# A change to a kernel

A Trainium2 kernel in Tile. Each change is traced through the code before it is run; then its result is given, and at the end why.

## The inputs

From the reference program:

~~~python
D_MODEL = 1024
BATCH = 1
SEQ = 256
DEPTH = 2
MLA_HEADS = 8
MLA_NOPE_DIM = 64
MLA_ROPE_DIM = 32
MLA_V_DIM = 64
MLA_Q_LORA = 256
MLA_KV_LORA = 128
ROPE_THETA = 10000.0
FOX_HEADS = 8
FOX_HEAD_DIM = 64
Q_BLOCK = 128
D_FF = 3584
N_EXPERTS = 8
TOP_K = 2
RMS_EPS = 1e-6
MLA_WIDTH = MLA_HEADS * MLA_V_DIM
FOX_WIDTH = FOX_HEADS * FOX_HEAD_DIM
MLA_QK_DIM = MLA_NOPE_DIM + MLA_ROPE_DIM
IN_WIDTHS = (MLA_Q_LORA, MLA_KV_LORA, MLA_ROPE_DIM, FOX_WIDTH, FOX_WIDTH, FOX_WIDTH, FOX_HEADS, D_MODEL, D_MODEL)
IN_COLS = sum(IN_WIDTHS)
N_DENSE = (DEPTH + 1) // 2
N_MOE = DEPTH // 2
kernel_name = "hybrid_mla_fox_gated_moe_adaln"
_drawn_inputs = setup_inputs
def setup_inputs(seed: int = 0) -> dict:
    key = jax.random.key(seed)
    ks = iter(jax.random.split(key, 40))
    def nrm(shape, scale):
        return jax.random.normal(next(ks), shape, jnp.float32) * scale
    def gain(shape):
        return 1.0 + nrm(shape, 0.02)
    x = nrm((BATCH, SEQ, D_MODEL), 1.0)
    c = nrm((BATCH, D_MODEL), 1.0)
    offsets = jax.random.randint(next(ks), (BATCH, 1), 0, 2048, dtype=jnp.int32)
    positions = offsets + jnp.arange(SEQ, dtype=jnp.int32)[None, :]
    return {
        "x": x,
        "c": c,
        "positions": positions,
        "ada_w": nrm((DEPTH, 2, D_MODEL, 3 * D_MODEL), 0.5 * D_MODEL ** -0.5),
        "ada_b": nrm((DEPTH, 2, 3 * D_MODEL), 0.02),
        "norm_mix_g": gain((DEPTH, D_MODEL)),
        "norm_ffn_g": gain((DEPTH, D_MODEL)),
        "w_in": nrm((DEPTH, D_MODEL, IN_COLS), D_MODEL ** -0.5),
        "b_forget": jax.random.uniform(next(ks), (DEPTH, FOX_HEADS), jnp.float32, 1.0, 4.0),
        "q_norm_g": gain((DEPTH, MLA_Q_LORA)),
        "w_uq": nrm((DEPTH, MLA_Q_LORA, MLA_HEADS * MLA_QK_DIM), MLA_Q_LORA ** -0.5),
        "kv_norm_g": gain((DEPTH, MLA_KV_LORA)),
        "w_ukv": nrm((DEPTH, MLA_KV_LORA, MLA_HEADS * (MLA_NOPE_DIM + MLA_V_DIM)), MLA_KV_LORA ** -0.5),
        "w_branch_mla": nrm((DEPTH, MLA_WIDTH, D_MODEL), MLA_WIDTH ** -0.5),
        "w_branch_fox": nrm((DEPTH, FOX_WIDTH, D_MODEL), FOX_WIDTH ** -0.5),
        "w_out": nrm((DEPTH, D_MODEL, D_MODEL), D_MODEL ** -0.5),
        "dense_w_gate": nrm((N_DENSE, D_MODEL, D_FF), D_MODEL ** -0.5),
        "dense_w_up": nrm((N_DENSE, D_MODEL, D_FF), D_MODEL ** -0.5),
        "dense_w_down": nrm((N_DENSE, D_FF, D_MODEL), D_FF ** -0.5),
        "moe_w_router": nrm((N_MOE, D_MODEL, N_EXPERTS), D_MODEL ** -0.5),
        "moe_w_gate": nrm((N_MOE, N_EXPERTS, D_MODEL, D_FF), D_MODEL ** -0.5),
        "moe_w_up": nrm((N_MOE, N_EXPERTS, D_MODEL, D_FF), D_MODEL ** -0.5),
        "moe_w_down": nrm((N_MOE, N_EXPERTS, D_FF, D_MODEL), D_FF ** -0.5),
        "final_norm_g": gain((D_MODEL,)),
    }
def setup_inputs(seed=0):
    import zlib
    import numpy as np
    out = dict(_drawn_inputs(seed))
    spreads = {}
    factors = {'norm_mix_g': 8.0,
     'norm_ffn_g': 3.563,
     'q_norm_g': 8.0,
     'kv_norm_g': 8.0,
     'final_norm_g': 2.908}
    for name, (base, spread) in spreads.items():
        noise = np.random.default_rng([zlib.crc32(name.encode()), seed]).standard_normal(out[name].shape)
        drawn = base * np.exp(spread * noise) if base else spread * noise
        out[name] = __import__('jax').numpy.asarray(drawn.astype(out[name].dtype))
    for name, factor in factors.items():
        out[name] = (out[name] * factor).astype(out[name].dtype)
    return out
~~~

## The kernel

This version passes the check below. Parts that the changes do not touch are left out, as marked.

~~~python
from contextlib import ExitStack, contextmanager
import concourse.bass as bass
import concourse.tile as tile
from concourse import mybir
from concourse._compat import with_exitstack
F32 = mybir.dt.float32
F32R = mybir.dt.float32r
BF16 = mybir.dt.bfloat16
I32 = mybir.dt.int32
AF = mybir.ActivationFunctionType
OP = mybir.AluOpType
AX = mybir.AxisListType
P = 128
D = 1024
KT = D // P
S = 256
NT = S // P
DEPTH = 2
H = 8
HD = 64
FF = 3584
NE = 8
EPS = 1e-6
NEG = -1e30
TWO_PI = 6.283185307179586
INV_FREQ = [1.0, 0.5623413324356079, 0.3162277638912201, 0.17782793939113617,
# ... lines 27 to 32 left out
MAGIC = 12582912.0
RAW_BUFS = 4
RAWX_BUFS = 7
GK = 3
FA = 1
PLACES = [["a", "b", "c", 0, 2, 4], [8, 10]]
GK0 = 3
WB = 8
WC = 0
MD = (2, 5)
LT = 3
HL_BUFS = 3
DBG = None
def dbg(name, ap):
    if DBG is not None:
        DBG(name, ap)
class Unit:
    def __init__(self, parts, zero=None):
        self.parts = parts
        self.zero = zero
class Work:
    def __init__(self, fn):
        self.fn = fn
# ... lines 56 to 64 left out
):
    nc = tc.nc
    PSUM = bass.MemoryType.PSUM
    cst = ctx.enter_context(tc.tile_pool(name="cst", bufs=1))
    wp = ctx.enter_context(tc.tile_pool(name="wp", bufs=1))
    sm = ctx.enter_context(tc.tile_pool(name="sm", bufs=2))
    ps = ctx.enter_context(tc.tile_pool(name="ps", bufs=1, space=PSUM))
    dr = ctx.enter_context(tc.tile_pool(name="dr", bufs=1, space=bass.MemoryType.DRAM))
    def pA():
        return ps.tile([P, 512], F32, tag="A", name="pA", bufs=4)
    def pB():
        return ps.tile([P, 512], F32, tag="B", name="pB", bufs=4)
# ... lines 77 to 80 left out
    ts = nc.vector.tensor_scalar
    ENG = mybir.EngineType
    NOSYNC = mybir.DependencyInfo(mybir.DependencyClass.NoSync, mybir.DependencyReason.DATA)
    @contextmanager
    def in_order(*engines):
        had = {i.name for i in nc.cur_bb.bb.instructions}
        yield
        last = {}
        for i in nc.cur_bb.bb.instructions:
            if i.name in had or i.engine not in engines:
                continue
            if i.engine in last:
                tc.add_manual_dep(i, last[i.engine].name, NOSYNC, reason="in_order")
            last[i.engine] = i
    def bcast_rows(ap, n):
        return bass.AP(tensor=ap.tensor, offset=ap.offset, ap=[[0, P]] + [list(d) for d in ap.ap][-n:])
    class Stream:
        def __init__(self):
            self.chunks = []
            self.items = []
            self.nd = 0
            self.ni = 0
            self.out = []
            self.popped = 0
            self.deferred = []
            self.slots = [(wp, "raw", RAW_BUFS)] * RAW_BUFS
            self.turn = 0
            self.held = []
            self.gates = []
        def chunk(self, loads, items):
            ch = {"loads": loads, "tile": None}
            self.chunks.append(ch)
            for k, it in enumerate(items):
                self.items.append((ch, it, k == len(items) - 1))
        def dma(self):
            if self.nd >= len(self.chunks):
                return
            ch = self.chunks[self.nd]
            self.nd += 1
            pool, tag, bufs = self.slots[self.turn % len(self.slots)]
            self.turn += 1
            t = pool.tile([P, 2048], F32, tag=tag, name="raw", bufs=bufs)
            ch["tile"] = t
            for dst, src in ch["loads"]:
                nc.sync.dma_start(dst(t), src)
        def prime(self):
            for _ in range(RAW_BUFS):
                self.dma()
        def widen(self, pool, n):
            k = self.turn % len(self.slots)
            self.slots = [(pool, "rawx", n)] * n + self.slots[k:] + self.slots[:k]
            self.turn = 0
            for _ in range(n):
                self.dma()
        def step(self, after=None):
            with ExitStack() as order:
                for ins in self.gates if after is None else after:
                    order.enter_context(tc.issue_after(ins))
                rest = self.step_()
            if after is not None:
                return rest
            with ExitStack() as order:
                for ins in self.gates:
                    order.enter_context(tc.issue_after(ins))
                rest()
        def step_(self):
# ... lines 147 to 151 left out
            else:
                hi = wp.tile([P, 2048], F32R, tag="hi", name="hi", bufs=HL_BUFS)
                lo = wp.tile([P, 2048], F32R, tag="lo", name="lo", bufs=HL_BUFS)
                if it.zero is not None:
                    nc.gpsimd.memset(it.zero(hi).bitcast(F32), 0.0)
                    nc.gpsimd.memset(it.zero(lo).bitcast(F32), 0.0)
                for dst, src in it.parts:
                    act(dst(hi), src(raw), AF.Copy)
                self.out.append((hi, lo))
            def rest():
                if not isinstance(it, Work):
                    for dst, src in it.parts:
                        tt(dst(lo), src(raw), dst(hi), op=OP.subtract)
                if last:
                    self.dma()
            return rest
        def run_deferred(self, force=False):
            rest = []
            for n, fn in self.deferred:
                if force or n <= 0:
                    fn()
                else:
                    rest.append((n - 1, fn))
            self.deferred = rest
        def defer(self, n, fn):
            self.deferred.append((n, fn))
        def hold(self, a, take, prod):
            self.held.append([a, take, None, prod])
        def late_pe(self):
            for h in self.held:
                h[2] = pA()
                h[3](h[2], h[0])
        def late_dve(self):
            for a, take, p, _ in self.held:
                take(p)
            self.held = []
        def pop(self):
            self.run_deferred()
            self.popped += 1
            while len(self.out) < self.popped + HL_BUFS - 1 and self.ni < len(self.items):
                self.step()
            return self.out[self.popped - 1]
    W = Stream()
    full = lambda n=2048: (lambda t: t[:, :n])
    grid = lambda n, k=KT, a=0, b=None: (
        lambda t: t[:, :k * n].rearrange("p (k f) -> p k f", f=n)[:, :, a:n if b is None else b])
    rows = lambda w: w.rearrange("(k p) f -> p k f", p=P)
    def chunk_ws(w, a, n=256):
        W.chunk([(grid(n, w.shape[0] // P), rows(w[:, a:a + n]))], [Unit([(full(w.shape[0] // P * n),) * 2])])
    def chunk_wm(w, a):
        for h in range(2):
            W.chunk([(grid(512, 4), rows(w[512 * h:512 * h + 512, a:a + 512]))], [Unit([(full(),) * 2])])
    def chunk_rows(w, r):
        for h in range(2):
            W.chunk([(grid(D, 2), rows(w[r + 256 * h:r + 256 * h + 256, :]))], [Unit([(full(),) * 2])])
    def chunk_in_a(l):
        chunk_ws(w_in[l], 0)
        raw_a = lambda a, b: grid(160, KT, a, b)
        raw_f = lambda t: t[:, KT * 160:KT * 168].rearrange("p (k f) -> p k f", f=8)
        dst = lambda a, b: grid(256, KT, a, b)
        parts = [(dst(0, 128), raw_a(0, 128)), (dst(128, 136), raw_f),
                 (dst(160, 176), raw_a(144, 160)), (dst(176, 192), raw_a(128, 144)),
                 (dst(192, 224), raw_a(128, 160)), (dst(224, 256), raw_a(128, 160))]
        W.chunk([(raw_a(0, 160), rows(w_in[l][:, 256:416])), (raw_f, rows(w_in[l][:, 1952:1960]))],
                [Unit(parts, zero=dst(136, 160))])
    def chunk_lora(l):
        raw_q = lambda a, b: (lambda t: t[:, :1536].rearrange("p (k h f) -> p k h f", k=2, h=H)[:, :, :, a:b])
        dst = lambda a, b: (lambda t: t[:].rearrange("p (k h f) -> p k h f", k=2, h=H)[:, :, :, a:b])
        W.chunk([(grid(768, 2), rows(w_uq[l]))],
                [Unit([(dst(0, 96), raw_q(0, 96)), (dst(96, 112), raw_q(80, 96)), (dst(112, 128), raw_q(64, 80))])])
        W.chunk([(full(1024), w_ukv[l])],
                [Unit([(lambda t, b=b: t[:, b * 512:b * 512 + 512].rearrange("p (h f) -> p h f", f=HD),
                        grid(P, H, b * HD, b * HD + HD)) for b in range(2)])])
    def chunk_ada(l, i, j, fn):
        for h in range(2):
            W.chunk([(grid(512, 4), rows(ada_w[l, i][512 * h:512 * h + 512, j * 512:j * 512 + 512]))],
                    [Work(lambda raw, h=h: fn(raw, h))])
    xp = ctx.enter_context(tc.tile_pool(name="xp", bufs=1))
    pre_cm = tc.tile_pool(name="pre", bufs=1, reuse_waits="tile")
    pre = pre_cm.__enter__()
    ini_cm = tc.tile_pool(name="ini", bufs=1)
    ini = ini_cm.__enter__()
    xs = ini.tile([P, NT, D], F32, name="xs")
    prm = ini.tile([P, P], F32, name="prm")
    prm2 = ini.tile([6, P], F32, name="prm2")
    cr = ini.tile([8, P], F32, name="cr")
    nc.sync.dma_start(cr, c.rearrange("o (b p) -> (o b) p", p=P))
    nc.sync.dma_start(xs, x[0].rearrange("(t p) d -> p t d", p=P))
    jp = pre.tile([P, P], I32, name="jp")
    nc.gpsimd.iota(jp, pattern=[[1, P]], base=0, channel_multiplier=-1)
    nc.gpsimd.dma_start(prm[0:96, :], ada_b.rearrange("l i (b p) -> (l i b) p", p=P))
    nc.gpsimd.dma_start(prm[96:112, :], norm_mix_g.rearrange("l (b p) -> (l b) p", p=P))
    nc.gpsimd.dma_start(prm[112:128, :], norm_ffn_g.rearrange("l (b p) -> (l b) p", p=P))
    nc.gpsimd.dma_start(prm2[0:4, :], q_norm_g.rearrange("l (b p) -> (l b) p", p=P))
    nc.gpsimd.dma_start(prm2[4:6, :], kv_norm_g)
    bfc = cst.tile([8, DEPTH], F32, name="bfc")
    nc.gpsimd.dma_start(bfc, b_forget.rearrange("l h -> h l"))
    posi = pre.tile([P, S], I32, name="posi")
    nc.gpsimd.dma_start(posi, bcast_rows(positions[0], 1))
    ident = cst.tile([P, P], F32, name="ident")
    ts(ident, jp, 0.0, None, op0=OP.is_equal)
    ones = cst.tile([P, P], F32, name="ones")
    nc.vector.memset(ones, 1.0)
    epsc = cst.tile([P, 1], F32, name="epsc")
    nc.vector.memset(epsc, EPS)
    mask3 = pre.tile([P, 3 * P], F32, name="mask3")
    nc.vector.memset(mask3[:, P:2 * P], 0.0)
    ts(mask3[:, 0:P], jp, 0.0, NEG, op0=OP.is_gt, op1=OP.mult)
    ts(mask3[:, 2 * P:], jp, 0.0, NEG, op0=OP.is_gt, op1=OP.mult)
    one8 = pre.tile([8, S], F32, name="one8")
    nc.vector.memset(one8, 1.0)
    invr = pre.tile([1, 8, 16], F32, name="invr")
    for j, v in enumerate(INV_FREQ):
        nc.gpsimd.memset(invr[:, :, j:j + 1], v)
    prmc = pre.tile([P, P], F32, name="prmc")
    prmc2 = pre.tile([P, 6], F32, name="prmc2")
    pt = pA()
    nc.tensor.transpose(pt[:, 0:8], cr, ident[:8, :8])
    sc = cst.tile([P, KT], F32, name="sc")
    act(sc, pt[:, 0:8], AF.Silu)
    mod = [[cst.tile([P, 24], F32, name=f"mod{l}{i}") for i in range(2)] for l in range(DEPTH)]
    gsc = [[cst.tile([P, KT], F32, name=f"gsc{l}{i}") for i in range(2)] for l in range(DEPTH)]
    gate_b = {}
    accs = {}
    def ada_acc(raw, h):
        w3 = grid(512, 4)(raw)
        if h == 0:
            accs[0] = sm.tile([P, 512], F32, tag="acc", name="acc")
        a = accs[0]
        for k in range(4):
            s_ = sc[:, 4 * h + k:4 * h + k + 1]
            if h == 0 and k == 0:
                ts(a, w3[:, k, :], s_, None, op0=OP.mult)
            else:
                stt(a, w3[:, k, :], s_, a, op0=OP.mult, op1=OP.add)
        return a
    def ada_sum(p, a, start=True):
        for b in range(4):
            mm(p[:, b:b + 1], a[:, b * P:b * P + P], ones[:, 0:1], start=start and b == 0, stop=b == 3,
               skip_group_check=True)
    def ada_cols(l, i, j, a):
        p = pA()
        ada_sum(p, a)
        ada_take(l, i, j, p)
    def ada_take(l, i, j, p):
        s = slice(4 * j, 4 * j + 4)
        pb = 24 * (2 * l + i)
        tt(mod[l][i][:, s], p[:, 0:4], prmc[:, pb + 4 * j:pb + 4 * j + 4], op=OP.add)
        if j in (2, 3):
            g0 = (96 if i == 0 else 112) + 8 * l + 4 * (j - 2)
            stt(gsc[l][i][:, 4 * (j - 2):4 * (j - 2) + 4], mod[l][i][:, s], 1.0, prmc[:, g0:g0 + 4],
                op0=OP.add, op1=OP.mult)
    def ada_first(l, i, j):
        def fn(raw, h):
            if h == 0:
                ada_acc(raw, h)
                return
            p = pA()
            w3 = grid(512, 4)(raw)
            for k in range(4):
                mm(p, sc[:, 4 + k:5 + k].to_broadcast([P, P]), w3[:, k, :], start=(k == 0), stop=False)
            mm(p, ones, accs[0], start=False, stop=True)
            cols = sm.tile([P, 4], F32, tag="cols", name="cols")
            for b in range(4):
                junk = pre.tile([P, P], F32, tag="junk", name="junk", bufs=2)
                stt(junk, p[:, b * P:b * P + P], 1.0, ident, op0=OP.mult, op1=OP.mult, accum_out=cols[:, b:b + 1])
            ada_take(l, i, j, cols)
        return fn
    def ada_fn(l, i, j):
        def fn(raw, h):
            a = ada_acc(raw, h)
            if h == 1:
                W.defer(2, lambda: ada_cols(l, i, j, a))
        return fn
    def ada_bcast_fn(l, i, j):
        def fn(raw, h):
            a = ada_acc(raw, h)
            def take(p):
                o = (j - 4) * 512
                tt(gate_b["g"][:, o:o + 512], p, gate_b["b"][:, o:o + 512], op=OP.add)
            if h == 1:
                W.hold(a, take, lambda p, a_: mm(p, ones, a_, start=True, stop=True))
        return fn
    for j in (2, 0):
        chunk_ada(0, 0, j, ada_first(0, 0, j))
    for l in range(DEPTH):
        early = [(l, 0, 4), (l, 0, 5)]
        rest = [(l, 1, j) for j in (2, 3, 0, 1)]
        early = (early + rest if l == 0 else rest + early)[6 - len(PLACES[l]):]
        def some(place):
            for e, at in zip(early, PLACES[l]):
                if at == place:
                    chunk_ada(*e, ada_fn(*e))
# ... lines 345 to 368 left out
        if l == 0:
# ... lines 370 to 372 left out
            for i in range(14):
                chunk_ws(dense_w_gate[0], i * 256)
                chunk_ws(dense_w_up[0], i * 256)
                if extra and i >= FA:
                    e = extra.pop(0)
                    chunk_ada(*e, ada_fn(*e) if len(extra) > 1 else ada_bcast_fn(*e))
                if (i >= 2 and i % 2 == 0) or i == 13:
                    chunk_rows(dense_w_down[0], (i - 2) // 2 * 512 if i < 13 else 6 * 512)
    last = None
    for e in range(NE):
        for j in range(7):
            chunk_wm(moe_w_gate[0, e], j * 512)
            chunk_wm(moe_w_up[0, e], j * 512)
            if last is not None:
                chunk_rows(moe_w_down[0, last[0]], last[1] * 512)
            last = (e, j)
    chunk_rows(moe_w_down[0, last[0]], last[1] * 512)
    W.prime()
    trig = pre.tile([P, 3, S], F32, name="trig")
    sgn = pre.tile([P, 1], F32, name="sgn")
    nc.vector.memset(sgn, 1.0)
    nc.vector.memset(sgn[64:80], -1.0)
    nc.vector.memset(sgn[96:112], -1.0)
    pt = pB()
    mm(pt[:, 0:2], invr[:].rearrange("o a b -> o (a b)"), ones[0:1, 0:2], start=True, stop=True)
    invc = pre.tile([P, 1], F32, name="invc")
    nc.vector.tensor_copy(invc, pt[:, 0:1])
    def rope_tables(pool):
        ang = pool.tile([P, S], F32, tag="yh0", name="ang")
        kk = pool.tile([P, S], F32, tag="yl0", name="kk")
        nc.vector.tensor_copy(kk, posi)
        ts(ang, kk, invc, None, op0=OP.mult)
        ts(kk, ang, 1.0 / TWO_PI, None, op0=OP.mult)
        ts(kk, kk, MAGIC, None, op0=OP.add)
        ts(kk, kk, -MAGIC, None, op0=OP.add)
        for cc in (C1, C2, C3):
            stt(ang, kk, -cc, ang, op0=OP.mult, op1=OP.add)
        ts(ang, ang, 3.1415925, -3.1415925, op0=OP.min, op1=OP.max)
        act(kk, ang, AF.Sin, scale=0.5)
        act(trig[:, 2, :], ang, AF.Sin)
        tt(kk, kk, kk, op=OP.mult)
        ts(trig[:, 0, :], kk, -2.0, 1.0, op0=OP.mult, op1=OP.add)
        ts(trig[:, 1, :], trig[:, 2, :], sgn, None, op0=OP.mult)
        nc.vector.tensor_copy(trig[64:96, 2, :], trig[64:96, 0, :])
        nc.vector.tensor_copy(trig[96:128, 2, :], trig[96:128, 1, :])
    xT = xp.tile([P, KT, S], F32, tag="xT", name="xT")
    for g in range(4):
        p = pA()
        for kk_ in range(2):
            for t in range(NT):
                k = 2 * g + kk_
                nc.tensor.transpose(p[:, kk_ * S + t * P:kk_ * S + t * P + P], xs[:, t, k * P:k * P + P], ident)
        nc.scalar.copy(xT[:, 2 * g:2 * g + 2, :], p)
    pt = pA()
    nc.tensor.transpose(pt[:, 0:128], prm, ident)
    nc.tensor.transpose(pt[:, 128:134], prm2, ident[:6, :6])
    nc.scalar.copy(prmc, pt[:, 0:128])
    nc.scalar.copy(prmc2, pt[:, 128:134])
    ini_cm.__exit__(None, None, None)
    hl_cm = tc.tile_pool(name="hl", bufs=1, reuse_waits="tile")
    hl = hl_cm.__enter__()
    class Sums:
        def __init__(self, direct):
            self.direct = direct
            self.t = None
            self.rest = []
        def add(self, k):
            sq = sm.tile([P, S], F32, tag="sq", name="sq", bufs=3)
            self.sq_ins = act(sq, xT[:, k, :], AF.Square).ins
            if k in self.direct:
                if k == self.direct[-1] and self.t is not None and k - 1 in self.direct:
                    self.part(self.t, False, False)
                    self.t = None
                self.part(sq, k == self.direct[0], k == self.direct[-1] and self.t is None)
            elif self.t is None:
                self.t = sq
            else:
                n = pre.tile([P, S], F32, tag="ssum", name="ssum", bufs=2)
                nc.gpsimd.tensor_tensor(n, self.t, sq, op=OP.add)
                self.t = n
        def part(self, sq, first, last):
            if first:
                self.p = pB()
            for t in range(NT):
                mm(self.p[:, 2 * t:2 * t + 2], sq[:, t * P:t * P + P], ones[:, 0:2], start=first and t == 0,
                   stop=last and t == NT - 1, skip_group_check=True)
    def warm(n):
        if n:
            p = pB()
            for _ in range(n):
                mm(p[:, 0:P], ones, ones, start=True, stop=True)
    def norm_of(sums, between=None, cols=True, busy=WB):
        with in_order(ENG.PE):
            if sums.t is not None:
                sums.part(sums.t, not sums.direct, True)
            p = sums.p
            warm(busy)
        if between is not None:
            between()
        v = sm.tile([P, NT, 3], F32, tag="nv", name="nv")
        y = sm.tile([P, NT, 5], F32, tag="ny", name="ny")
        yi = sm.tile([P, NT], I32, tag="nyi", name="nyi")
        w = sm.tile([P, NT], F32, tag="nw", name="nw")
        with in_order(ENG.DVE):
            ts(v[:, :, 0], p[:, 0:4:2], 1.0 / D, EPS, op0=OP.mult, op1=OP.add)
            ts(yi, v[:, :, 0].bitcast(I32), 1, None, op0=OP.logical_shift_right)
            for n in (1, 2):
                ts(v[:, :, n], v[:, :, 0], 0.25 ** n, None, op0=OP.mult)
            ts(y[:, :, 0].bitcast(I32), yi, -1.0, float(0x5f3759df), op0=OP.mult, op1=OP.add)
            for n in range(3):
                for t in range(NT):
                    c = y[:, t, n:n + 1]
                    stt(w[:, t:t + 1], c, c, v[:, t, n:n + 1], op0=OP.mult, op1=OP.mult)
                if n == 2:
                    ts(y[:, :, 4], y[:, :, 2], -0.125, None, op0=OP.mult)
                for t in range(NT):
                    c = y[:, t, 2 * n:2 * n + 1] if n == 2 else y[:, t, n:n + 1]
                    ts(y[:, t, n + 1:n + 2], w[:, t:t + 1], -3.0, c, op0=OP.add, op1=OP.mult)
        y = y[:, :, 3]
        if cols:
            with in_order(ENG.PE):
                for t in range(NT):
                    mm(p[:, S + t * P:S + t * P + P], y[:, t:t + 1].to_broadcast([P, P]), ident, start=True, stop=True)
                warm(WC)
        return y, p[:, S:2 * S]
    def rms_of(pool, pss, spans):
        w = spans[-1][1]
        v = pool.tile([P, 512], F32, tag="t1", name="rmv", bufs=1)
        r = pool.tile([P, 512], F32, tag="t0", name="rms", bufs=1)
        y = sm.tile([P, 512], F32, tag="acc", name="rmy")
        for a, b, n in spans:
            act(v[:, a:b], pss[:, a:b], AF.Identity, bias=epsc, scale=1.0 / n)
        act(r[:, :w], v[:, :w], AF.Ln)
        act(r[:, :w], r[:, :w], AF.Exp, scale=-0.5)
# ... lines 507 to 510 left out
    def modulate(l, i, pss):
        _, r = norm_of(pss, W.late_pe) if isinstance(pss, Sums) else pss
        hh = hl.tile([P, KT, S], F32R, tag="hh", name="hh")
        hL = hl.tile([P, KT, S], F32R, tag="hl", name="hL")
        us = {}
        def first(k):
            us[k] = sm.tile([P, S], F32, tag="u", name="u", bufs=2)
            stt(us[k], xT[:, k, :], gsc[l][i][:, k:k + 1], r, op0=OP.mult, op1=OP.mult)
        with in_order(ENG.DVE, ENG.Activation):
            first(0)
            for k in range(KT):
                a = act(hh[:, k, :], us[k], AF.Identity, bias=mod[l][i][:, k:k + 1])
                if k + 1 < KT:
                    first(k + 1)
                v = stt(hL[:, k, :], us[k], mod[l][i][:, k:k + 1], hh[:, k, :], op0=OP.add, op1=OP.subtract)
                if k == (GK if l + i else GK0):
                    W.gates = [a.ins, v.ins]
        W.late_dve()
        return hh, hL
    def ws3(o, wh, wl, xh, xl, start, stop, **kw):
        mm(o, wh, xh, start=start, stop=False, **kw)
        mm(o, wh, xl, start=False, stop=False, **kw)
        mm(o, wl, xh, start=False, stop=stop, **kw)
    def wm3(o, wh, wl, xh, xl, start, stop):
        mm(o, xh, wh, start=start, stop=False)
        mm(o, xh, wl, start=False, stop=False)
        mm(o, xl, wh, start=False, stop=stop)
    def unit_ws(o, u, xh, xl, kts=KT, n=256, m0=0):
        h3 = u[0][:, :kts * n].rearrange("p (k f) -> p k f", f=n)
        l3 = u[1][:, :kts * n].rearrange("p (k f) -> p k f", f=n)
        for m in range(2):
            f = slice((m0 + m) * P, (m0 + m) * P + P)
            for k in range(kts):
                ws3(o[:, m * S:m * S + S], h3[:, k, f], l3[:, k, f], xh[:, k, :], xl[:, k, :], k == 0, k == kts - 1)
    def two_ws(hh, hL):
        u = [W.pop() for _ in range(2)]
        p = [pA() for _ in range(2)]
        for k in range(KT):
            for i in range(2):
                h3, l3 = [a[:].rearrange("p (k f) -> p k f", f=256) for a in u[i]]
                for m in range(2):
                    f = slice(m * P, m * P + P)
                    ws3(p[i][:, m * S:m * S + S], h3[:, k, f], l3[:, k, f], hh[:, k, :], hL[:, k, :],
                        k == 0 and m == 0, k == KT - 1 and m == 1, skip_group_check=True)
        return p
    def mixer(l, pss, router=None):
        with tc.tile_pool(name=f"me{l}", bufs=1, reuse_waits="tile") as me, \
                tc.tile_pool(name=f"mx{l}", bufs=1, reuse_waits="tile") as mx, \
                tc.tile_pool(name=f"mw{l}", bufs=2, reuse_waits="tile") as mw:
            hh, hL = modulate(l, 0, pss)
            dbg(f"hh{l}", hh)
            dbg(f"hL{l}", hL)
# ... lines 563 to 565 left out
            lq = mx.tile([P, 3, S], F32, tag="yh1", name="lq")
            act(lq[:, 0:2, :], p0, AF.Square)
            act(lq[:, 2, :], p1[:, 0:S], AF.Square)
            kr = mx.tile([P, 3, S], F32, tag="yl1", name="kr")
            act(kr[64:96, 0, :], p1[32:64, S:2 * S], AF.Copy)
# ... lines 571 to 573 left out
            fz = me.tile([P, 4, S], F32, tag="vf", name="fz")
# ... lines 575 to 581 left out
            dcum = dr.tile([8, S], F32, name=f"dcum{l}")
            nc.gpsimd.dma_start(dcum, ncum)
            ncb = me.tile([P, H, S], F32, tag="ncb", name="ncb")
            nc.gpsimd.dma_start(ncb, dcum[:].rearrange("(o h) t -> o h t", o=1).to_broadcast([P, H, S]))
            fqT = me.tile([P, 4, S], F32, tag="fq", name="fqT")
            fkT = me.tile([P, 4, S], F32, tag="fk", name="fkT")
            def f_proj(dst, half, scale):
                p = pA()
                unit_ws(p, W.pop(), hh, hL)
                act(dst[:, 2 * half:2 * half + 2, :], p, AF.Copy, scale=scale)
# ... lines 592 to 598 left out
            lh = mx.tile([P, 3, S], F32R, tag="yh0", name="lh")
            ll = mx.tile([P, 3, S], F32R, tag="yl0", name="ll")
# ... lines 601 to 607 left out
            kT = mx.tile([P, H, S], F32, tag="kT", name="kT")
# ... lines 609 to 612 left out
            ncc = mx.tile([P, NT, 8], F32, tag="ncc", name="ncc")
# ... lines 614 to 616 left out
            qT = mx.tile([P, H, S], F32, tag="qT", name="qT")
# ... lines 618 to 640 left out
            vm = me.tile([P, NT, 512], F32, tag="vm", name="vm")
            vf = me.tile([P, NT, 512], F32, tag="vf", name="vf")
# ... lines 643 to 647 left out
            def d_table(h):
                dm = mw.tile([P, 3 * P], F32, tag="dm", name="dm")
                nc.gpsimd.tensor_scalar(dm[:, 0:P], ncb[:, h, 0:P], ncc[:, 0, h:h + 1], None, op0=OP.subtract)
                nc.gpsimd.tensor_scalar(dm[:, P:], ncb[:, h, :], ncc[:, 1, h:h + 1], None, op0=OP.subtract)
                nc.gpsimd.tensor_tensor(dm, dm, mask3, op=OP.add)
                return dm
            yh = {b: mx.tile([P, 4, S], F32R, tag=f"yh{b}", name="yh") for b in range(2)}
            yl = {b: mx.tile([P, 4, S], F32R, tag=f"yl{b}", name="yl") for b in range(2)}
            sg = {}
            st = {}
            def att_s(i):
# ... lines 659 to 669 left out
                pr_ = mw.tile([P, 3 * P], F32, tag="pr", name="pr", bufs=3)
                mx_ = mw.tile([P, 8], F32, tag="mx", name="mx", bufs=3)
# ... lines 672 to 682 left out
            def att_t(i):
                pr_ = st[i]
                p = pB()
                for a in range(3):
                    nc.tensor.transpose(p[:, a * P:a * P + P], pr_[:, a * P:a * P + P], ident)
                pt_ = mw.tile([P, 3 * P], F32, tag="pt", name="pt", bufs=2)
                nc.scalar.copy(pt_, p[:, 0:3 * P])
                st[i] = pt_
# ... lines 691 to 705 left out
            def filler():
# ... lines 707 to 718 left out
                for g in range(8):
                    p = pA()
                    unit_ws(p, W.pop(), hh, hL)
                    if g % 4 == 0:
                        sg[g // 4] = mx.tile([P, KT, S], F32, tag=("qT", "kT")[g // 4], name="sg")
# ... lines 724 to 753 left out
            mh = hl.tile([P, KT, S], F32R, tag="hh", name="mh")
            ml = hl.tile([P, KT, S], F32R, tag="hl", name="ml")
            for half in range(2):
# ... lines 757 to 763 left out
                for g in range(2):
                    m = 4 * half + 2 * g
                    t0 = mw.tile([P, 2, S], F32, tag="t0", name="t0", bufs=1)
                    t1 = mw.tile([P, 2, S], F32, tag="t1", name="t1", bufs=1)
# ... lines 768 to 784 left out
    def dense(pss):
        with tc.tile_pool(name="ff", bufs=2, reuse_waits="tile") as fp:
            hh, hL = modulate(0, 1, pss)
            yp = [pB() for _ in range(4)]
            def down(prev, u, first, last):
                ah, al = prev
                h3 = u[0][:].rearrange("p (a f) -> p a f", f=D)
                l3 = u[1][:].rearrange("p (a f) -> p a f", f=D)
                for a in range(2):
                    for m in range(KT):
                        o = yp[m // 2][:, (m % 2) * S:(m % 2) * S + S]
                        f = slice(m * P, m * P + P)
                        ws3(o, h3[:, a, f], l3[:, a, f], ah[:, a, :], al[:, a, :],
                            first and a == 0 and m % 2 == 0, last and a == 1 and m % 2 == 1, skip_group_check=True)
            q = []
            nd = 0
            for i in range(14):
# ... lines 802 to 806 left out
                sl = fp.tile([P, 512], F32, tag="sl", name="sl")
# ... lines 808 to 811 left out
                ah = fp.tile([P, 2, S], F32R, tag="ah", name="ah", bufs=4)
                al = fp.tile([P, 2, S], F32R, tag="al", name="al", bufs=4)
# ... lines 814 to 827 left out
    def moe(l, pss):
        with tc.tile_pool(name="ma", bufs=1, reuse_waits="tile") as ma, \
                tc.tile_pool(name="rx", bufs=1, reuse_waits="tile") as rx, \
                tc.tile_pool(name="mo", bufs=1, reuse_waits="tile") as mo, \
                tc.tile_pool(name="mv", bufs=2, reuse_waits="tile") as mv:
            W.widen(rx, RAWX_BUFS)
            h1 = mo.tile([P, NT, D], F32R, tag="h1", name="h1")
            h2 = mo.tile([P, NT, D], F32R, tag="h2", name="h2")
            XG = {}
            OHM = {}
            def onehot(e):
                oh = mv.tile([P, NT, 2 * P], F32R, tag="oh", name="oh")
                for t in range(NT):
                    for a in range(2):
                        ts(oh[:, t, a * P:a * P + P], slot, rank[:, t, e + a:e + a + 1], None, op0=OP.is_equal)
                OHM[e] = oh
            def modulated(p, xh, xl, k, n):
                v = sm.tile([P, S], F32, tag="sq", name="gv", bufs=3)
                g_, s_ = gsc[l][1][:, k:k + 1], mod[l][1][:, k:k + 1]
                if k in MD:
                    ts(v[:, 0:n], p, g_, s_, op0=OP.mult, op1=OP.add)
                else:
                    act(v[:, 0:n], p, AF.Identity, scale=g_, bias=s_)
                i1 = act(xh[:, k, 0:n], v[:, 0:n], AF.Copy)
                i2 = tt(xl[:, k, 0:n], v[:, 0:n], xh[:, k, 0:n], op=OP.subtract)
                return [i1.ins, i2.ins]
            def gather(e, ks=range(KT)):
                oh = OHM[e]
                if e not in XG:
                    XG[e] = [mv.tile([P, KT, 2 * P], F32R, tag=n, name=n, bufs=1) for n in ("xh", "xl")]
# ... lines 858 to 867 left out
            def proj(p, e, ahead=()):
                xh, xl = XG[e - e % 2]
                o = (e % 2) * P
                for half in range(2):
                    u = W.pop()
                    for k in range(4):
                        kk2 = 4 * half + k
                        wm3(p, u[0][:, k * 512:k * 512 + 512], u[1][:, k * 512:k * 512 + 512],
                            xh[:, kk2, o:o + P], xl[:, kk2, o:o + P], kk2 == 0, kk2 == KT - 1)
                        if kk2 < len(ahead):
                            W.gates = ahead[kk2]()
            xp_ = {}
            def split1(t, g):
                act(h1[:, t, g * 512:g * 512 + 512], xp_[t, g], AF.Copy, scale=rc[:, t:t + 1])
            def split2(t, g):
                o = slice(g * 512, g * 512 + 512)
                stt(h2[:, t, o], xp_[t, g], rc[:, t:t + 1], h1[:, t, o], op0=OP.mult, op1=OP.subtract)
            def between():
                rest.append(W.step([pss.sq_ins]))
                for k in (6, 7):
                    router(k)
                lgs = sm.tile([P, S], F32, tag="u", name="lgs", bufs=2)
                nc.scalar.copy(lgs[0:8], pl[0:8, 0:S])
                for t in range(NT):
                    for g in range(2):
                        p = pA()
                        for k in range(4):
                            nc.tensor.transpose(p[:, k * P:k * P + P], xT[:, 4 * g + k, t * P:t * P + P], ident)
                        xp_[t, g] = p
                    nc.tensor.transpose(pt[:, 8 * t:8 * t + 8], lgs[0:8, t * P:t * P + P], ident[:8, :8])
# ... lines 898 to 900 left out
            L = mo.tile([P, NT, NE], F32, tag="L", name="L")
            with in_order(ENG.PE, ENG.Activation, ENG.DVE):
# ... lines 903 to 908 left out
                x2 = xp.tile([P, NT, D], F32, tag="xT", name="x2")
                def keep(t, g):
                    nc.scalar.copy(x2[:, t, g * 512:g * 512 + 512], xp_[t, g])
# ... lines 912 to 925 left out
            OHT = {}
            def onehot_t(e):
                oh = OHM[e - e % 2]
                a = e % 2
                p = pB()
                for t in range(NT):
                    mm(p[:, t * P:t * P + P], oh[:, t, a * P:a * P + P], idr, start=True, stop=True)
                o = mv.tile([P, S], F32R, tag="oht", name="oht")
                act(o, p[:, 0:S], AF.Copy)
                OHT[e] = o
            def gated(y, g):
                f = slice(g * 512, g * 512 + 512)
                yh = ma.tile([P, 512], F32R, tag="yh", name="yh")
                yl = ma.tile([P, 512], F32R, tag="yl", name="yl")
                v = sm.tile([P, 512], F32, tag="acc", name="yg")
                tt(v, y, gate_b["g"][:, f], op=OP.mult)
                act(yh, v, AF.Copy)
                tt(yl, v, yh, op=OP.subtract)
                return yh, yl
            def scatter(e, o, y):
                for g in range(2):
                    yh, yl = gated(y[g], g)
                    for t in range(NT):
                        f = slice(g * 512, g * 512 + 512)
                        p = pB()
                        mm(p, o[:, t * P:t * P + P], yh, start=True, stop=False)
                        mm(p, o[:, t * P:t * P + P], yl, start=False, stop=True)
                        stt(x2[:, t, f], p, comb[:, t, e:e + 1], x2[:, t, f], op0=OP.mult, op1=OP.add)
            Y = {}
            def trans(a, tags=("ath", "atl")):
                p = pB()
                for k in range(4):
                    nc.tensor.transpose(p[:, k * P:k * P + P], a[:, k * P:k * P + P], ident)
                ah, al = [mv.tile([P, KT, 2 * P] if n[0] == "x" else [P, 4, P], F32R, tag=n, name=n, bufs=1)[:, 0:4, 0:P]
                          for n in tags]
                act(ah, p, AF.Copy)
                tt(al, p[:].rearrange("p (a s) -> p a s", a=4), ah, op=OP.subtract)
                return ah, al
            def down(e, j, at):
                ah, al = at
                if j == 0:
                    Y[e] = [pB() for _ in range(2)]
                for half in range(2):
                    u = W.pop()
                    for k in range(2):
                        f = 2 * half + k
                        for g in range(2):
                            w0 = k * D + g * 512
                            wm3(Y[e][g], u[0][:, w0:w0 + 512], u[1][:, w0:w0 + 512], ah[:, f, :], al[:, f, :],
                                j == 0 and f == 0, j == 6 and f == 3)
# ... lines 976 to 982 left out
            for e in range(NE):
                for j in range(7):
# ... lines 985 to 990 left out
                    sl = sm.tile([P, 512], F32, tag="acc", name="sl")
# ... lines 992 to 1012 left out
            gfin = rx.tile([P, 2048], F32, tag="rawx", name="gfin", bufs=RAWX_BUFS)[:, 0:D]
# ... lines 1014 to 1017 left out
            fs = mo.tile([P, NT, 4], F32, tag="fs", name="fs")
            junk = [ma.tile([P, 512], F32, tag=n, name=n) for n in ("yh", "yl")]
# ... lines 1020 to 1037 left out
    rank = cst.tile([P, NT, NE], F32, name="rank")
    comb = cst.tile([P, NT, NE], F32, name="comb")
    ovf = cst.tile([1, 1], I32, name="ovf")
    slot = cst.tile([P, P], F32, name="slot")
    nc.gpsimd.iota(slot, pattern=[[1, P]], base=0, channel_multiplier=0, allow_small_or_imprecise_dtypes=True)
    before = cst.tile([P, NT, NE, NE], F32, name="before")
    nc.gpsimd.iota(before, pattern=[[0, NT], [-1, NE], [1, NE]], base=0, channel_multiplier=0,
                   allow_small_or_imprecise_dtypes=True)
    ts(before, before, 0.0, 1.0, op0=OP.is_ge, op1=OP.add)
    idr = cst.tile([P, P], F32R, name="idr")
    nc.scalar.activation(idr, ident, AF.Copy)
    tri = cst.tile([P, P], BF16, name="tri")
    ts(tri, jp, 0.0, None, op0=OP.is_gt)
    onb = cst.tile([P, P], BF16, name="onb")
    nc.vector.memset(onb, 1.0)
    wr = cst.tile([P, KT, NE], F32, name="wr")
    tb = cst.tile([P, NE], F32, name="tb")
    gate_b["g"] = cst.tile([P, D], F32, name="gateb")
    gate_b["b"] = gate_b["g"]
    def routing(mo, L, p):
        tag = lambda n, w=NE, dt=F32: mo.tile([P, NT, w], dt, tag=n, name=n)
        four = lambda n: sm.tile([P, NT, NE, NE], F32, tag="sq", name=n, bufs=3)
# ... lines 1060 to 1065 left out
        tt(gt, gt, before, op=OP.is_ge)
# ... lines 1067 to 1069 left out
        ts(msk, n, 2.0, None, op0=OP.is_lt)
# ... lines 1071 to 1076 left out
        most = mo.tile([P, 1], F32, tag="most", name="most")
        ts(a, msk, -1000.0, 1000.0, op0=OP.mult, op1=OP.add)
        def finish():
            tt(rank, a, p[:, 0:16].rearrange("p (t e) -> p t e", t=NT), op=OP.add)
            nc.vector.tensor_reduce(most, p[:, 16:24], axis=AX.X, op=OP.max)
        def weigh():
            m = tag("rm", 2)
            bc = lambda i: m[:, :, i:i + 1].to_broadcast([P, NT, NE])
            nc.vector.tensor_reduce(m[:, :, 0:1], L, axis=AX.X, op=OP.max)
            tt(comb, L, bc(0), op=OP.subtract)
            act(comb, comb, AF.Exp)
            tt(comb, comb, msk, op=OP.mult)
            nc.vector.tensor_reduce(m[:, :, 1:2], comb, axis=AX.X, op=OP.add)
            nc.vector.reciprocal(m[:, :, 1:2], m[:, :, 1:2])
            tt(comb, comb, bc(1), op=OP.mult)
            nc.vector.tensor_copy(ovf, most[0:1])
        return finish, weigh
    def overflow(mo, mv, h1, h2, modulated, scatter):
        cnt = nc.values_load(ovf[0:1, 0:1], min_val=0, max_val=S)
        with tc.If(cnt > P):
            with tc.For_i(0, NE, 1) as i:
# ... lines 1098 to 1100 left out
                def weights(src, k):
                    t = wp.tile([P, 2048], F32, tag="raw", name="raw", bufs=RAW_BUFS)
                    nc.sync.dma_start(t[:].rearrange("p (k f) -> p k f", k=k), rows(src))
                    hi = wp.tile([P, 2048], F32R, tag="hi", name="hi", bufs=HL_BUFS)
                    lo = wp.tile([P, 2048], F32R, tag="lo", name="lo", bufs=HL_BUFS)
                    act(hi, t, AF.Copy)
                    tt(lo, t, hi, op=OP.subtract)
                    return hi, lo
                oh = mv.tile([P, NT, 2 * P], F32R, tag="oh", name="oh")
                rk = mo.tile([P, NT], F32, tag="rk", name="rk")
                ts(rk, rank[:, :, 0], float(P), None, op0=OP.subtract)
                for t in range(NT):
                    ts(oh[:, t, 0:P], slot, rk[:, t:t + 1], None, op0=OP.is_equal)
                xh = mv.tile([P, KT, 2 * P], F32R, tag="xh", name="xh", bufs=1)
                xl = mv.tile([P, KT, 2 * P], F32R, tag="xl", name="xl", bufs=1)
                for g in range(4):
                    p = pB()
                    for a in range(2):
                        k = 2 * g + a
# ... lines 1120 to 1125 left out
                    for a in range(2):
                        modulated(p[:, a * S:a * S + P], xh, xl, 2 * g + a, P)
                p = pB()
                for t in range(NT):
                    mm(p[:, t * P:t * P + P], oh[:, t, 0:P], idr, start=True, stop=True)
                oht = mv.tile([P, S], F32R, tag="oht", name="oht")
                act(oht, p[:, 0:S], AF.Copy)
                y = [pB() for _ in range(2)]
                for j in range(7):
                    gu = []
                    for w in (wg, wu):
                        p = pA()
                        for half in range(2):
                            u = weights(w[512 * half:512 * half + 512, j * 512:j * 512 + 512], 4)
# ... lines 1140 to 1144 left out
                    sl = sm.tile([P, 512], F32, tag="acc", name="sl")
                    act(sl, gu[0], AF.Silu)
                    tt(sl, sl, gu[1], op=OP.mult)
                    p = pB()
                    for k in range(4):
                        nc.tensor.transpose(p[:, k * P:k * P + P], sl[:, k * P:k * P + P], ident)
                    ah = mv.tile([P, 4, P], F32R, tag="ath", name="ath", bufs=1)
                    al = mv.tile([P, 4, P], F32R, tag="atl", name="atl", bufs=1)
# ... lines 1153 to 1164 left out
                for tab in (rank, comb):
                    mvd = mo.tile([P, NT, NE], F32, tag="mvd", name="mvd")
                    nc.vector.tensor_copy(mvd[:, :, 0:NE - 1], tab[:, :, 1:NE])
                    nc.vector.tensor_copy(tab[:, :, 0:NE - 1], mvd[:, :, 0:NE - 1])
    pss = Sums(range(KT))
    for k in range(KT):
        pss.add(k)
    pss = norm_of(pss, busy=0)
    for _ in range(10):
        W.step()
    dbg("xT0", xT)
    dbg("mod00", mod[0][0][:, 0:16])
    dbg("gsc00", gsc[0][0])
    pss = mixer(0, pss)
    dbg("xT1", xT)
    with tc.issue_after(W.gates[0]):
        nc.scalar.dma_start(wr, moe_w_router[0].rearrange("(k p) e -> p k e", p=P))
    with tc.issue_after(W.gates[0]):
        nc.scalar.dma_start(gate_b["g"], bcast_rows(ada_b[1, 1, 2 * D:3 * D], 1))
    pss = dense(pss)
    dbg("xT2", xT)
    rl = []
    def router(k):
        if k == 0:
            rl.append(pB())
            for n in range(KT):
                mm(rl[0][:, S + 16:S + 24], mod[1][1][:, n:n + 1].to_broadcast([P, P]), wr[:, n, :], start=(n == 0),
                   stop=(n == KT - 1))
            nc.vector.tensor_copy(tb, rl[0][:, S + 16:S + 24])
        u = sm.tile([P, S], F32, tag="u", name="u", bufs=2)
        ts(u, xT[:, k, :], gsc[1][1][:, k:k + 1], None, op0=OP.mult)
        mm(rl[0][0:8, 0:S], wr[:, k, :], u, start=(k == 0), stop=(k == KT - 1))
    pss = mixer(1, pss, router)
    dbg("xT3", xT)
    hl_cm.__exit__(None, None, None)
    pre_cm.__exit__(None, None, None)
    moe(1, pss)
_INS = ['x', 'c', 'positions', 'ada_w', 'ada_b', 'norm_mix_g', 'norm_ffn_g', 'w_in', 'b_forget', 'q_norm_g', 'w_uq',
        'kv_norm_g', 'w_ukv', 'w_branch_mla', 'w_branch_fox', 'w_out', 'dense_w_gate', 'dense_w_up', 'dense_w_down',
        'moe_w_router', 'moe_w_gate', 'moe_w_up', 'moe_w_down', 'final_norm_g']
_OUTS = [((1, 256, 1024), 'float32')]
def kernel(**inputs):
# ... lines 1207 to 1213 left out
    for name in _INS:
        a = _np.ascontiguousarray(inputs[name])
        arrays[f"in_{name}_dram"] = a
        args.append(nc.dram_tensor(f"in_{name}_dram", a.shape, _mybir.dt.from_np(a.dtype), kind="ExternalInput").ap())
    for i, (shape, dtype) in enumerate(_OUTS):
        dt = _mybir.dt.from_np(_np.dtype(dtype))
        args.append(nc.dram_tensor(f"out_{i}_dram", shape, dt, kind="ExternalOutput").ap())
    with _tile.TileContext(nc) as tc:
        trunk(tc, *args)
    r = _run(nc, [arrays], core_ids=[0])
# ... lines 1224 to 1226 left out
~~~

## The check

Each version is built for the chip and then run in the instruction-level simulator with its race detector on. The run must end, and the outputs must be finite and agree with the reference within bounds. A version can fail by a data race, a semaphore race, a deadlock, NaN or inf, wrong values, a read of memory that it has not written, or a refusal by the build. The simulator fills memory that was never written with NaN and refuses most reads of bytes that still belong to an earlier tile. Tile gives a tile its slot at its first write; tiles of one tag take their slots in the order in which the code first writes them, while other ready work may be reordered; a deadlock over slots is found when the kernel is built.

## Change 1, to the kernel above

~~~diff
--- before.py
+++ after.py
@@ -237,11 +237,11 @@
     cr = ini.tile([8, P], F32, name="cr")
     nc.sync.dma_start(cr, c.rearrange("o (b p) -> (o b) p", p=P))
     nc.sync.dma_start(xs, x[0].rearrange("(t p) d -> p t d", p=P))
+    nc.scalar.dma_start(prm[0:96, :], ada_b.rearrange("l i (b p) -> (l i b) p", p=P))
+    nc.scalar.dma_start(prm[96:112, :], norm_mix_g.rearrange("l (b p) -> (l b) p", p=P))
+    nc.scalar.dma_start(prm[112:128, :], norm_ffn_g.rearrange("l (b p) -> (l b) p", p=P))
     jp = pre.tile([P, P], I32, name="jp")
     nc.gpsimd.iota(jp, pattern=[[1, P]], base=0, channel_multiplier=-1)
-    nc.gpsimd.dma_start(prm[0:96, :], ada_b.rearrange("l i (b p) -> (l i b) p", p=P))
-    nc.gpsimd.dma_start(prm[96:112, :], norm_mix_g.rearrange("l (b p) -> (l b) p", p=P))
-    nc.gpsimd.dma_start(prm[112:128, :], norm_ffn_g.rearrange("l (b p) -> (l b) p", p=P))
     nc.gpsimd.dma_start(prm2[0:4, :], q_norm_g.rearrange("l (b p) -> (l b) p", p=P))
     nc.gpsimd.dma_start(prm2[4:6, :], kv_norm_g)
     bfc = cst.tile([8, DEPTH], F32, name="bfc")
@@ -423,14 +423,9 @@
                 k = 2 * g + kk_
                 nc.tensor.transpose(p[:, kk_ * S + t * P:kk_ * S + t * P + P], xs[:, t, k * P:k * P + P], ident)
         nc.scalar.copy(xT[:, 2 * g:2 * g + 2, :], p)
-    pt = pA()
-    nc.tensor.transpose(pt[:, 0:128], prm, ident)
-    nc.tensor.transpose(pt[:, 128:134], prm2, ident[:6, :6])
-    nc.scalar.copy(prmc, pt[:, 0:128])
-    nc.scalar.copy(prmc2, pt[:, 128:134])
-    ini_cm.__exit__(None, None, None)
-    hl_cm = tc.tile_pool(name="hl", bufs=1, reuse_waits="tile")
-    hl = hl_cm.__enter__()
+    sums = sm.tile([P, NT], F32, tag="xsum", name="xsum", bufs=1)
+    for t in range(NT):
+        act(xs[:, t, :], xs[:, t, :], AF.Square, accum_out=sums[:, t:t + 1])
     class Sums:
         def __init__(self, direct):
             self.direct = direct
@@ -461,12 +456,16 @@
             p = pB()
             for _ in range(n):
                 mm(p[:, 0:P], ones, ones, start=True, stop=True)
-    def norm_of(sums, between=None, cols=True, busy=WB):
-        with in_order(ENG.PE):
-            if sums.t is not None:
-                sums.part(sums.t, not sums.direct, True)
-            p = sums.p
-            warm(busy)
+    def norm_of(sums, between=None, cols=True, first=None):
+        if first is None:
+            with in_order(ENG.PE):
+                if sums.t is not None:
+                    sums.part(sums.t, not sums.direct, True)
+                p = sums.p
+                warm(WB)
+            first = p[:, 0:4:2]
+        else:
+            p = pB()
         if between is not None:
             between()
         v = sm.tile([P, NT, 3], F32, tag="nv", name="nv")
@@ -474,7 +473,7 @@
         yi = sm.tile([P, NT], I32, tag="nyi", name="nyi")
         w = sm.tile([P, NT], F32, tag="nw", name="nw")
         with in_order(ENG.DVE):
-            ts(v[:, :, 0], p[:, 0:4:2], 1.0 / D, EPS, op0=OP.mult, op1=OP.add)
+            ts(v[:, :, 0], first, 1.0 / D, EPS, op0=OP.mult, op1=OP.add)
             ts(yi, v[:, :, 0].bitcast(I32), 1, None, op0=OP.logical_shift_right)
             for n in (1, 2):
                 ts(v[:, :, n], v[:, :, 0], 0.25 ** n, None, op0=OP.mult)
@@ -1166,12 +1165,19 @@
                     mvd = mo.tile([P, NT, NE], F32, tag="mvd", name="mvd")
                     nc.vector.tensor_copy(mvd[:, :, 0:NE - 1], tab[:, :, 1:NE])
                     nc.vector.tensor_copy(tab[:, :, 0:NE - 1], mvd[:, :, 0:NE - 1])
-    pss = Sums(range(KT))
-    for k in range(KT):
-        pss.add(k)
-    pss = norm_of(pss, busy=0)
-    for _ in range(10):
+    pss = norm_of(None, first=sums)
+    for n in range(10):
         W.step()
+        if n == 1:
+            pt = pA()
+            nc.tensor.transpose(pt[:, 0:128], prm, ident)
+            nc.scalar.copy(prmc, pt[:, 0:128])
+    pt = pA()
+    nc.tensor.transpose(pt[:, 128:134], prm2, ident[:6, :6])
+    nc.scalar.copy(prmc2, pt[:, 128:134])
+    ini_cm.__exit__(None, None, None)
+    hl_cm = tc.tile_pool(name="hl", bufs=1, reuse_waits="tile")
+    hl = hl_cm.__enter__()
     dbg("xT0", xT)
     dbg("mod00", mod[0][0][:, 0:16])
     dbg("gsc00", gsc[0][0])
~~~

### Trace

1. The hunks, in order.
 - Hunk 1: the three loads of `prm` move from the `nc.gpsimd` queue to `nc.scalar`. Rows 0:96, 96:112 and 112:128 are unchanged.
 - Hunk 2: the transposes of `prm` and `prm2`, the copies into `prmc` and `prmc2`, the exit of `ini` and the opening of `hl` are removed from this place. A tile `xsum` [P, 2] (pool `sm`) and two in-place Square activations on `xs` with `accum_out` are added.
 - Hunk 3: `norm_of` gains `first`. When it is given, no `Sums` is read and `p = pB()` is fresh.
 - Hunk 4: the first DVE instruction reads `first` in place of `p[:, 0:4:2]`.
 - Hunk 5: the opening `Sums` loop goes, and `norm_of(None, first=sums)` replaces it. Ten `W.step()` calls follow. After the one with n = 1, `prm` is transposed and copied into `prmc`. After the loop come `prm2` to `prmc2`, the exit of `ini` and the opening of `hl`.

2. Hunk 1. Is a DMA legal on the scalar queue, and who waits for it? `nc.scalar.dma_start` is a plain fp32 copy without a cast, which the HWDGE path allows. The three loads fill rows 0..95, 96..111 and 112..127, so all 128 rows are written. The reader is `nc.tensor.transpose(pt[:, 0:128], prm, ident)`, and Tile makes its waits from the tile accesses. Nothing depended on the gpsimd queue's order. Closed.

3. Hunk 2, the squares. Does `act(xs[:, t, :], xs[:, t, :], AF.Square, accum_out=sums[:, t:t + 1])` spoil `xs` for the transposes? The four groups that build `xT` stand before it in the code and read `xs[:, t, k * P:k * P + P]`, so the overwrite is a write after read on a tracked tile. In-place input and output have the same address and step, so each element is read before its own write. `sums[:, 0]` holds the sum over D = 1024 of token p, and `sums[:, 1]` that of token 128 + p. The old product with `ones` gave the same layout in `p[:, 0:4:2]`: column 0 for t = 0, column 2 for t = 1. Shapes [P, 2] agree.

4. Hunks 3 and 4. Is anything of the new `p` read without a write? With `first` given, the DVE chain reads `first`, `v`, `yi`, `y` and `w`. The matmuls then write `p[:, S + t * P:S + t * P + P]`, which is 256:384 and 384:512, each with start and stop true. The returned range is `p[:, S:2 * S]`, fully written. Columns 0:256 are left unwritten and nothing printed reads them. `W.late_pe` is not called, since `between` is None, as it was for the old opening call. `modulate` takes the tuple by its `else pss` arm. Closed.

5. Pools. `pre` was opened before `ini`, and `hl` is still opened after `ini` exits, so the nesting is kept. `hl` is now bound late, but `modulate` and `mixer` use it only from `mixer(0, pss)` on. `xsum` adds 8 bytes per partition before padding; the sum is not needed.

6. Hunk 5, the ten steps. Which items do the first ones take? The first chunks entered into `W` come from `for j in (2, 0): chunk_ada(0, 0, j, ada_first(0, 0, j))`; no printed call adds one earlier. `chunk_ada` makes one chunk per h, each with one `Work`. So the items are:
 - item 0: j = 2, h = 0
 - item 1: j = 2, h = 1
 - item 2: j = 0, h = 0
 - item 3: j = 0, h = 1
 `W.prime()` calls only `dma`, which moves `nd` to 4 and leaves `ni` at 0.

7. Trip n = 0. `W.step()` runs item 0. In `ada_first`, `if h == 0:` calls `ada_acc` and returns. `prmc` is not touched.

8. Trip n = 1. `W.step()` runs item 1, whose h is 1. The matmuls into `p` follow, then four `stt` into `cols`, then `ada_take(l, i, j, cols)` directly, with no `W.defer`. With l = 0, i = 0, j = 2: s = 8:12, pb = 0, and the line `tt(mod[l][i][:, s], p[:, 0:4], prmc[:, pb + 4 * j:pb + 4 * j + 4], op=OP.add)` reads `prmc[:, 8:12]`. As j is in (2, 3), g0 = 96 and the next `stt` reads `prmc[:, 96:100]`.

9. Who writes those columns before that? The only writer of `prmc` is now `nc.scalar.copy(prmc, pt[:, 0:128])`. It stands under `if n == 1:`, after the `W.step()` of the same trip. The removed block used to do this before any step. At the `tt` of trip 1, `prmc` has had no write under any name; `prmc = pre.tile(...)` only names it.

10. Could the work be put off past the copy? Part of `step_` is left out. The printed `rest()` skips `Work` items except for `self.dma()`, and `step` calls `rest()` before it returns when `after` is None. So the call of `fn` lies in the unprinted branch. Whichever half of `step_` holds it, it must fall inside this `W.step()`, unless an unseen line queues it; the printed queue `deferred` is used only by `ada_fn` and drained by `pop`, which no trip calls, and the printed `held` is used only by `ada_bcast_fn`.

11. Could Tile order the later copy before the read? Dependencies come from access history in code order, so the later copy is a write after read and would wait for the `tt`. The dependence runs the wrong way.

12. The remaining places. Trip n = 3 reads `prmc[:, 0:4]` after the copy and is sound. Later `ada_cols` calls run from `pop`, in the mixer and in `dense`. `prmc2` is written after the loop, with columns 128:134 of its own `pt` bank; no printed step reads it earlier. `xs`, `prm` and `prm2` live in `ini`, which now exits after their last readers.

13. Weighing. The early read of `prmc` in trip 1 is certain on every schedule, since no earlier write exists. It concerns the columns that feed `mod[0][0][:, 8:12]` and `gsc[0][0][:, 0:4]`. The memory is unwritten at that point, so the forecast is a refusal of the read of unwritten data, met before NaN could reach an output. The remaining doubt is whether the builder itself objects first.

Verdict before the run: it reads memory that it has not written, or goes out of bounds (chance of passing: 4 in 100).

### Result

The version read memory that it had not written, or went out of bounds.

~~~text
RuntimeError: Attempt to read data for sbuf tensor prmc_124 (id: 19) accessed memory that's uninitialized
~~~

## Trying a fix

Steps 8 and 9 found it: `prmc_124` is the tile `prmc`, read by `ada_take` in trip 1. The repair must place the `prmc` copy before item 1; running the block after trip 0 does so and keeps it among the steps.

~~~diff
--- before.py
+++ after.py
@@ -1169,5 +1169,5 @@
     for n in range(10):
         W.step()
-        if n == 1:
+        if n == 0:
             pt = pA()
             nc.tensor.transpose(pt[:, 0:128], prm, ident)
~~~

Item 0 has h = 0 and only fills the accumulator, so the copy after trip 0 precedes every printed read of `prmc`, in code order and so in the dependences. All 128 columns are written from a `prm` whose three loads cover all rows. `prmc2` is first needed in the mixer. The bank comes from the four of tag A one turn earlier and adds no tile. Left are an unprinted early reader and a late fault of the new sums; both look unlikely. Chance of passing: 91 in 100.

The patched version passed the check.

The run confirms that the copy after item 0 comes soon enough, and no second fault showed; the patched version was not run on a chip. The patch cures the fault by order alone and keeps the change, giving up one trip of delay for the transpose and copy. That `prmc2` "is first needed in the mixer" rests on left-out lines, since no printed line reads it. No other printed place needs mending.

## Why change 1 failed

The rule that decides it is that a tile's write must stand before its first read in code order, because Tile draws its dependences from the accesses in that order. The message names the tile that was read unwritten, and the code shows the order. Before the change, the copy stood ahead of every `W.step()`. A chip would be harmed too: the code gives the `tt` whatever bytes lay in SBUF, so `mod[0][0][:, 8:12]` and `gsc[0][0][:, 0:4]` would be wrong (not run).

The trace in hindsight. Steps 6 to 9 decided it, and they hold. Step 10 rested on the left-out part of `step_`; the result settles that doubt, since the read did come before any write. Step 13's doubt whether the builder objects first is settled too: the fault was a refused read of SBUF data. The pass of the patched version agrees with steps 2 to 5 and 12, which found no second fault.

To carry over. When a change moves a tile's first write into or past queued work, list which queued item each call runs and check that the write stands, in code order, before the first item that reads the tile.
